# A change to a kernel

A Trainium2 kernel in Tile. Each change is traced through the code before it is run; then its result is given, and at the end why.

## The inputs

From the reference program:

~~~python
D_MODEL = 1024
BATCH = 1
SEQ = 256
DEPTH = 2
GRID_W = 64
CTX_LEN = 256
EPS = 1e-6
DIFF_HEADS = 6
DIFF_DH = 64
DIFF_QK = DIFF_HEADS * 2 * DIFF_DH
DIFF_V = DIFF_HEADS * 2 * DIFF_DH
FOURIER_GROUPS = 4
FOURIER_GC = 64
FOURIER_W = FOURIER_GROUPS * FOURIER_GC
EVEN_IN = 2 * DIFF_QK + DIFF_V + FOURIER_W
EVEN_MIX = DIFF_V + FOURIER_W
Q_BLOCK = 128
ROPE_BASE = 10000.0
ROPE_PAIRS = DIFF_DH // 4
CHUNK = 128
SGU_GROUPS = 8
SGU_GC = 128
SGU_W = SGU_GROUPS * SGU_GC
ODD_IN = 2 * SGU_W
PEER_HEADS = 8
N_KEYS = 128
N_EXPERTS = N_KEYS * N_KEYS
PEER_TOPK = 16
PEER_DQ = 256
PEER_HALF = PEER_DQ // 2
PEER_BLOCK = 128
N_EVEN = (DEPTH + 1) // 2
N_ODD = DEPTH // 2
kernel_name = 'hybrid_diffattn_fourier_sgu_peer_dit'
_drawn_inputs = setup_inputs
def setup_inputs(seed: int = 0) -> dict:
    key = jax.random.key(seed)
    ks = jax.random.split(key, 24)
    D = D_MODEL
    def nrm(k, shape, s):
        return jax.random.normal(k, shape, jnp.float32) * s
    return {
        'x': nrm(ks[0], (BATCH, SEQ, D), 1.0),
        'c': nrm(ks[1], (BATCH, D), 1.0),
        'ctx': nrm(ks[2], (BATCH, CTX_LEN, D), 1.0),
        'c_ctx': nrm(ks[3], (D,), 1.0),
        'ada_w': nrm(ks[4], (DEPTH, D, 6 * D), 0.5 * D ** -0.5),
        'ada_b': nrm(ks[5], (DEPTH, 6 * D), 0.02),
        'norm1_g': 1.0 + nrm(ks[6], (DEPTH, D), 0.02),
        'norm2_g': 1.0 + nrm(ks[7], (DEPTH, D), 0.02),
        'final_g': 1.0 + nrm(ks[8], (D,), 0.02),
        'even_w_in': nrm(ks[9], (N_EVEN, D, EVEN_IN), D ** -0.5),
        'even_w_out': nrm(ks[10], (N_EVEN, EVEN_MIX, D), EVEN_MIX ** -0.5),
        'diff_lambda': nrm(ks[11], (N_EVEN, 4, DIFF_DH), 0.1),
        'diff_norm_g': 1.0 + nrm(ks[12], (N_EVEN, 2 * DIFF_DH), 0.02),
        'odd_w_in': nrm(ks[13], (N_ODD, D, ODD_IN), D ** -0.5),
        'odd_b_in': nrm(ks[14], (N_ODD, ODD_IN), 0.02),
        'sgu_norm_g': 1.0 + nrm(ks[15], (N_ODD, SGU_W), 0.02),
        'sgu_w': nrm(ks[16], (N_ODD, SGU_GROUPS, CHUNK, CHUNK), 0.5 * CHUNK ** -0.5),
        'sgu_b': 1.0 + nrm(ks[17], (N_ODD, SGU_GROUPS, CHUNK), 0.02),
        'odd_w_out': nrm(ks[18], (N_ODD, SGU_W, D), SGU_W ** -0.5),
        'peer_wq': nrm(ks[19], (DEPTH, D, PEER_HEADS * PEER_DQ), D ** -0.5),
        'peer_keys': nrm(ks[20], (DEPTH, PEER_HEADS, 2, N_KEYS, PEER_HALF), PEER_HALF ** -0.5),
        'peer_u': nrm(ks[21], (DEPTH, N_EXPERTS, D), D ** -0.5),
        'peer_v': nrm(ks[22], (DEPTH, N_EXPERTS, D), 0.5),
    }
def setup_inputs(seed=0):
    import zlib
    import numpy as np
    out = dict(_drawn_inputs(seed))
    spreads = {}
    factors = {'norm1_g': 4.394,
     'norm2_g': 9.095,
     'final_g': 9.051,
     'diff_norm_g': 6.034,
     'odd_b_in': 7.672,
     'sgu_norm_g': 50.073,
     'sgu_b': 26.782}
    for name, (base, spread) in spreads.items():
        noise = np.random.default_rng([zlib.crc32(name.encode()), seed]).standard_normal(out[name].shape)
        drawn = base * np.exp(spread * noise) if base else spread * noise
        out[name] = jnp.asarray(drawn.astype(out[name].dtype))
    for name, factor in factors.items():
        out[name] = (out[name] * factor).astype(out[name].dtype)
    return out
~~~

## The kernel

This version passes the check below. Parts that the changes do not touch are left out, as marked.

~~~python
import math
from contextlib import ExitStack
import numpy as np
import concourse.bass as bass
import concourse.tile as tile
from concourse import mybir
from concourse._compat import with_exitstack
F32 = mybir.dt.float32
F32R = mybir.dt.float32r
F16 = mybir.dt.float16
I32 = mybir.dt.int32
U32 = mybir.dt.uint32
AF = mybir.ActivationFunctionType
OP = mybir.AluOpType
AX = mybir.AxisListType
PSUM = bass.MemoryType.PSUM
P = 128
D = 1024
KT = 8
T = 256
W = T + 2
LATE = 4
EPS = 1e-6
NEG = -3.0e38
LAM_INIT = 0.8 - 0.6 * math.exp(0.0)
C_NORM = 0
C_ADAB = C_NORM + 5 * 8
C_HEADG = C_ADAB + 2 * 48
C_BU = C_HEADG + 1
C_SGUG = C_BU + 8
C_END = C_SGUG + 8
K_PERM = 0
K_COS = K_PERM + 128
K_SIN = K_COS + 256
K_DFT = K_SIN + 256
K_CH = K_DFT + 1024
K_IOTA = K_CH + 256
K_END = K_IOTA + 128
K_ID = K_END
K_FOLD = K_ID + 128
RAW_BUFS = 4
HL_BUFS = 3
MIX_BUFS = 6
POOL_KT = 5
RT = 4
TB = 8
GSCALE = 16384.0
TAIL = "F0 s0 s1 s2 F1 s3 F2 F3 s4 fc u3 S t4 A n3 b d0 N S d1 v4 c1 u4 t5 c0 w00 v5 w11 w12 u5 n4 w06 w01 w03 n5 w13 S w04 w07 w16 w14 w05 w02 w15 w10 w17".split()
SGU = "V0 S V1 S R E0 E1 V2 S V3 S E2 E3 V4 S V5 S E4 E5 V6 S V7 S E6 E7 r m0 m1 U6 S G6 U7 S G7 N p0 x0 p1 x1 l0 p2 x2 l1 p3 x3 l2 w00 w10 p4 x4 l3 w01 w11 p5 x5 l4 w02 w12 p6 x6 l5 w03 w13 p7 x7 l6 w04 w14 l7 S w05 w15 w06 w16 w07 w17".split()
START = "Lc Lx M0 sc M1 M2 M3 M4 M5 sx ic ix b S M6 S rc nc2 nc1 nc0 rx nc6 nx1 nx2 nc3 M7 nx0 nx3 C0 S nx4 M8 S Dc0 M9 S Dx0 Q000 M10 nx5 S Q010 M11 nc4 M12 Q020 nx7 S nc5 M13 Q030 M14 nc7 M15 nx6 C1 Q100 S Lk Q110 Dx1 Dc1 a Q120 S Q021 Q130 Q121 Q001 S Q101 Q111 a S Q031 a a Q011 V0 Q131 a Q220 S Q200 a a K Q230 Q210 Q221 a S Q201 V1 a S Q231 S Q211 a V2".split()
HEADS = "k sum a turn ks a S score a q a rk a kc blend a qs values rq sc norm a S".split()
ADA_AT = list(range(68, 116, 6)) + list(range(132, 190, 4)) + list(range(190, 256, 2))
class Stream:
# ... lines 54 to 57 left out
        self.raw = {}
# ... lines 59 to 65 left out
        self.held = 1
        self.cur = 0
    def add(self, src, n, kind, pool=0):
        for i in range(n):
            self.specs.append((src[i], kind, pool))
    def load(self):
        while self.loaded < len(self.specs) and self.loaded < self.freed + RAW_BUFS:
            t = self.raw_pool.tile([P, 1024], F32, name="raw")
            self.nc.sync.dma_start(t, self.specs[self.loaded][0])
            self.raw[self.loaded] = t
            self.loaded += 1
    def _free(self, n):
        self.gone.add(n)
        while self.freed in self.gone:
            self.gone.remove(self.freed)
            self.freed += 1
        self.load()
    def _split(self, n):
        nc = self.nc
        raw = self.raw.pop(n)
        pool = self.hl_pools[self.specs[n][2]]
        hi = pool.tile([P, KT, P], F32R, name="whi")
        lo = pool.tile([P, KT, P], F32R, name="wlo")
# ... lines 89 to 115 left out
    def next(self):
        while callable(self.specs[self.pos][1]):
            self.pos += 1
        n = self.pos
        assert self.specs[n][1] == "split"
        if n not in self.hl:
            self.ahead()
        self.pos += 1
        self.cur = self.specs[n][2]
        return self.hl.pop(n)
    def next_raw(self):
        n = self.pos
        assert self.specs[n][1] == "raw"
        self.load()
        self.pos += 1
        return n, self.raw.pop(n)
@with_exitstack
def trunk(ctx, tc, a, out):
    nc = tc.nc
    ctx.enter_context(tc.manual_schedule())
    stat = ctx.enter_context(tc.tile_pool(name="stat", bufs=1))
    raws = ctx.enter_context(tc.tile_pool(name="raws", bufs=RAW_BUFS))
    hls = ctx.enter_context(tc.tile_pool(name="hls", bufs=HL_BUFS))
    ps = ctx.enter_context(tc.tile_pool(name="ps", bufs=2, space=PSUM))
    V, A_, G = nc.vector, nc.scalar, nc.gpsimd
    def mmb():
        return ps.tile([P, 512], F32, name="mm", bufs=2)
    def gb():
        return ps.tile([P, 512], F32, name="gg", bufs=2)
    def accb():
        return ps.tile([P, 512], F32, name="acc", bufs=4)
    S = Stream(nc, raws, hls)
# ... lines 148 to 160 left out
    def peer_specs(l):
        for i in range(2):
            S.add(a[f"wq{l}"][8 * i:8 * i + 8], 8, "split")
        for j, n in enumerate(("eu", "ev")):
            for i in range(128):
                S.add(a[f"{n}{l}"][i:i + 1], 1, "split")
                if l == 0 and i + 128 * j in ADA_AT:
                    S.add(a["ada1t"][ADA_AT.index(i + 128 * j):], 1, lambda u: ada.pair(u))
# ... lines 169 to 174 left out
    cT = stat.tile([P, KT, 2], F32, name="cT")
    A_.dma_start(cT, a["cT"])
    cols = stat.tile([P, C_END], F32, name="cols")
    x = stat.tile([P, KT, T], F32, name="x")
    ident = stat.tile([P, P], F32, name="ident")
    ones = stat.tile([P, 1], F32, name="ones")
    rep = stat.tile([P, P, RT], F16, name="rep")
    V.memset(ones, 1.0)
    mhalf = stat.tile([P, 2], F32, name="mhalf")
    V.memset(mhalf, -0.5)
    blocks = stat.tile([P, 96], F32, name="blocks")
    mod = stat.tile([P, 2, 48], F32, name="mod")
    sc1 = stat.tile([P, 8], F32, name="sc1")
    thi = stat.tile([P, KT, W], F32R, name="thi")
    tlo = stat.tile([P, KT, W], F32R, name="tlo")
    def ncol(i, n=1):
        return cols[:, i:i + n]
    cs = stat.tile([P, KT, 2], F32, name="cs")
    A_.activation(cs, cT, AF.Silu)
    def lin(p, unit, xhi, xlo, order=range(KT), first=True, last=True, n=T, passes=(0, 1, 2)):
        (whi, wlo), o = unit, p[:, :n]
        terms = (whi, xhi), (whi, xlo), (wlo, xhi)
        for j, k in enumerate(order):
            for i in passes:
                w, t = terms[i]
                nc.tensor.matmul(o, lhsT=w[:, k, :], rhs=t[:, k, :n], start=first and j == 0 and i == passes[0],
                                 stop=last and j == len(order) - 1 and i == passes[-1])
    def wide_part(o, part, act, kk, start, stop):
        (whi, wlo), (th, tl), k = part, act, kk % 4
        wh = whi[:, 2 * k:2 * k + 2, :].rearrange("p a c -> p (a c)")
        wl = wlo[:, 2 * k:2 * k + 2, :].rearrange("p a c -> p (a c)")
        nc.tensor.matmul(o, lhsT=th[:, kk, :], rhs=wh, start=start, stop=False, skip_group_check=True)
        nc.tensor.matmul(o, lhsT=th[:, kk, :], rhs=wl, start=False, stop=False, skip_group_check=True)
        nc.tensor.matmul(o, lhsT=tl[:, kk, :], rhs=wh, start=False, stop=stop, skip_group_check=True)
    def wide(outs, acts):
        for half in range(2):
            u = S.next()
            S.ahead()
            for k in range(4 * half, 4 * half + 4):
                for i, o in enumerate(outs):
                    wide_part(o, u, acts[i], k, k == 0 and i % 2 == 0, k == KT - 1 and i % 2 == 1)
    def sums(p, sq, first, last):
        for tt in range(2):
            nc.tensor.matmul(p[:, tt:tt + 1], lhsT=sq[:, tt * P:(tt + 1) * P], rhs=ones,
                             start=first and tt == 0, stop=last and tt == 1, skip_group_check=True)
    def inv_rms(pool, p, width):
        m = pool.tile([P, 4], F32, name="ir")
        V.tensor_scalar(m[:, 0:2], p[:, 0:2], 1.0 / width, EPS, op0=OP.mult, op1=OP.add)
        G.tensor_tensor(m[:, 2:4], m[:, 0:2], mhalf, op=OP.pow)
        return m[:, 2:4]
    def spread(r, bank=gb):
        p = bank()
        for tt in range(2):
            nc.tensor.matmul(p[:, tt * P:(tt + 1) * P], lhsT=r[:, tt:tt + 1].to_broadcast([P, P]), rhs=ident,
                             start=True, stop=True)
        return p[:, :T]
    class Norm:
        def __init__(self, pool, scale, shift, lag):
            self.pool, self.scale, self.shift, self.low, self.lag = pool, scale, shift, [], lag
            self.acc = pool.tile([P, T], F32, name="acc", bufs=1)
            both = shift[:, :, None].to_broadcast([P, KT, W - T])
            A_.activation(thi[:, :, T:], both, AF.Copy)
            V.tensor_tensor(tlo[:, :, T:], both, thi[:, :, T:].bitcast(F32), op=OP.subtract)
        def feed(self, k):
            sc = self.scale[:, k:k + 1]
            A_.activation(thi[:, k, :T], x[:, k, :], AF.Identity, scale=sc)
            self.low += [k]
            if len(self.low) > self.lag:
                self.lows(1)
            if not self.lag:
                self.square(k)
        def square(self, k):
            if k == 0:
                A_.activation(self.acc, x[:, k, :], AF.Square)
            else:
                sq = self.pool.tile([P, T], F32, name="sq", bufs=2)
                A_.activation(sq, x[:, k, :], AF.Square)
                (V if self.lag else G).tensor_tensor(self.acc, self.acc, sq, op=OP.add)
        def lows(self, n):
            for k in self.low[:n]:
                V.scalar_tensor_tensor(tlo[:, k, :T], x[:, k, :], self.scale[:, k:k + 1],
                                       thi[:, k, :T].bitcast(F32), op0=OP.mult, op1=OP.subtract)
            self.low = self.low[n:]
# ... lines 258 to 300 left out
        def total(self):
            p = gb()
            sums(p, self.acc, True, True)
            self.i = inv_rms(self.pool, p, D)
        def factor(self):
            self.r = self.pool.tile([P, T], F32, name="r", bufs=1)
            A_.activation(self.r, spread(self.i), AF.Copy)
        def scaled(self, k):
            t = self.pool.tile([P, T], F32, name="nt", bufs=6)
            V.scalar_tensor_tensor(t, x[:, k, :], self.scale[:, k:k + 1], self.r, op0=OP.mult, op1=OP.mult)
            return t
        def evict(self, p, i, evict):
            q = self.pool.tile([P, T + 1], F32, name="q")
            V.tensor_tensor(q[:, :T], p[i][:, :T], self.r, op=OP.mult)
            V.tensor_copy(q[:, T:], p[i][:, T:T + 1])
            evict(i, q[:, :T], q[:, T:])
    class LastNorm:
        def __init__(self, pool, g):
            self.pool, self.g, self.p = pool, g, gb()
            self.acc = [pool.tile([P, T], F32, name=f"acc{i}", bufs=1) for i in range(2)]
            self.o = pool.tile([P, KT, T], F32, name="fo", bufs=1)
            self.late = None
        def feed(self, k):
# ... lines 324 to 328 left out
            sq = self.pool.tile([P, T], F32, name="sq", bufs=4)
# ... lines 330 to 339 left out
        def end(self):
            p = spread(inv_rms(self.pool, self.p, D))
            r = self.pool.tile([P, T], F32, name="r", bufs=1)
            A_.activation(r, p, AF.Copy)
            for k in range(2):
                G.tensor_tensor(self.o[:, k, :], self.o[:, k, :], r, op=OP.mult)
            for k in (2, 3, 4, 5, 6, 7):
                V.scalar_tensor_tensor(self.o[:, k, :], x[:, k, :], self.g[:, k:k + 1], p, op0=OP.mult, op1=OP.mult)
                if k == 3:
                    self.store(2)
                    self.store(0)
                elif k % 2:
                    self.store(k - 1)
        def store(self, k):
            nc.sync.dma_start(out[:, k:k + 2, :], self.o[:, k:k + 2, :])
    class Ada:
        def __init__(self):
            self.n, self.done = 0, 0
        def folding(self, t):
            self.fold = t
            nc.sync.dma_start(t, a["consts"][:, K_FOLD:])
# ... lines 361 to 374 left out
        def pair(self, u):
            for j in range(2):
                self.add(u[:, 512 * j:512 * j + 512])
        def cols(self):
            o, n = 16 + 4 * self.done, 4 * (self.n // KT - self.done)
            r = blocks[:, :4 * n].rearrange("p (c b) -> p c b", b=4)
            p = gb()
            for b in range(4):
                nc.tensor.matmul(p[:, :n], lhsT=self.fold[:, 96 - 32 * b:224 - 32 * b], rhs=r[:, :, b],
                                 start=b == 0, stop=b == 3)
            V.tensor_tensor(mod.rearrange("p l c -> p (l c)")[:, o:o + n], p[:, :n], ncol(C_ADAB + o, n), op=OP.add)
            self.done = self.n // KT
    ada = Ada()
    class AdaLoads:
        def __init__(self, pool, bufs, lag, src):
            self.pool, self.bufs, self.lag, self.src = pool, bufs, lag, src
            self.tiles, self.loaded = {}, 0
            self.load(bufs)
        def load(self, upto):
            while self.loaded < min(upto, self.src.shape[0]):
                t = self.pool.tile([P, 512], F32, name="ada", bufs=self.bufs)
                nc.sync.dma_start(t, self.src[self.loaded])
                self.tiles[self.loaded] = t
                self.loaded += 1
        def step(self, n):
            for _ in range(n):
                if ada.n < self.src.shape[0]:
                    ada.add(self.tiles.pop(ada.n))
                    self.load(ada.n + self.bufs - self.lag)
    def mod_scale(o, sc, g):
        V.scalar_tensor_tensor(o, sc, 1.0, g, op0=OP.add, op1=OP.mult)
    def split_to(hi, lo, src):
        A_.activation(hi, src, AF.Copy)
        V.tensor_tensor(lo, src, hi.bitcast(F32), op=OP.subtract)
    def residual(nrm, d, p, gate):
        V.scalar_tensor_tensor(x[:, d, :], p, gate, x[:, d, :], op0=OP.mult, op1=OP.add)
        nrm.feed(d)
    with ExitStack() as mx:
        hst = ExitStack()
        hp = hst.enter_context(tc.tile_pool(name="m0h", bufs=1, side="right"))
        chi = hp.tile([P, KT, T], F32R, name="chi")
        clo = hp.tile([P, KT, T], F32R, name="clo")
        big = mx.enter_context(tc.tile_pool(name="m0", bufs=1))
        cst = big.tile([P, K_END], F32, name="cst")
        vt = big.tile([P, 4, 768], F32, name="vt")
        ft = big.tile([P, 2, 256], F32, name="ft")
        mhi = big.tile([P, KT, T], F32R, name="mhi")
        mlo = big.tile([P, KT, T], F32R, name="mlo")
        lamb = big.tile([P, 256], F32, name="lamb")
        ob = big.tile([P, 6, T], F32, name="ob")
        hg = big.tile([P, 1], F32, name="hg")
        with tc.tile_pool(name="m0n", bufs=2) as npl:
            xc = npl.tile([P, KT, T], F32, name="xc", bufs=1)
            A_.dma_start(cols, a["cols"])
            S.load()
            A_.dma_start(ident, a["consts"][:, K_ID:K_FOLD])
            sh = npl.tile([P, KT, 2], F32, name="sh", bufs=1)
            sc = npl.tile([P, KT, 2], F32, name="sc", bufs=1)
            b2 = npl.tile([P, 16, 2], F32, name="b2", bufs=1)
            xn = npl.tile([P, KT, T], F32, name="xn", bufs=1)
            csr = npl.tile([P, KT, 4], F32R, name="csr", bufs=1)
            A_.activation(csr[:, :, 0:2], cs, AF.Copy)
            V.tensor_tensor(csr[:, :, 2:4], cs, csr[:, :, 0:2].bitcast(F32), op=OP.subtract)
            rows = {}
            def modulation(n):
# ... lines 440 to 442 left out
                if c < 2:
                    m, u = S.next_raw()
                    u = u.rearrange("p (k c) -> p k c", k=2)
                    for k in range(2):
                        nc.tensor.matmul(rows[c][0:2, :], lhsT=cs[:, 2 * q + k, :], rhs=u[:, k, :],
                                         start=q == 0 and k == 0, stop=q == 3 and k == 1)
                    S._free(m)
                    return
                u = S.next()
                for k in range(2):
                    for j in range(2):
                        rhs = u[j].rearrange("p a b -> p (a b)")[:, k * 512:k * 512 + 512]
                        nc.tensor.matmul(rows[c][0:4, :], lhsT=csr[:, 2 * q + k, :], rhs=rhs,
                                         start=q == 0 and k == 0 and j == 0, stop=q == 3 and k == 1 and j == 1)
            def columns(half):
                w = 2 + 2 * half
                ar = npl.tile([4, 1024], F32, name="ar", bufs=1)
                A_.activation(ar[:w, 0:512], rows[2 * half][0:w, :], AF.Copy)
                A_.activation(ar[:w, 512:1024], rows[2 * half + 1][0:w, :], AF.Copy)
                p = gb()
                for n in range(8):
                    nc.tensor.transpose(p[:, w * n:w * n + w], ar[:w, n * P:(n + 1) * P], ident[0:w, 0:w])
                pv = p[:, :8 * w].rearrange("p (s c m) -> p s c m", s=2, m=w)
                k = slice(4 * half, 4 * half + 4)
                bias = b2.rearrange("p (s c) m -> p s c m", s=2)[:, :, k]
                for i, o in enumerate((sh, sc)):
                    V.tensor_tensor(o[:, k], pv[:, i, :, 0:2], bias[:, i], op=OP.add)
                    if half:
# ... lines 471 to 474 left out
            def square_sums(src):
                sq = npl.tile([P, KT, T], F32, name="sq")
                A_.activation(sq, src, AF.Square)
                for n in (4, 2, 1):
                    V.tensor_tensor(sq[:, :n, :], sq[:, :n, :], sq[:, n:2 * n, :], op=OP.add)
                return sq[:, 0, :]
            def inv(sq):
                p = gb()
                sums(p, sq, True, True)
                return inv_rms(npl, p, D)
            def rstd(r):
                t = npl.tile([P, T], F32, name="rstd")
                A_.activation(t, spread(r), AF.Copy)
                return t
            def normalize(eng, j, k):
                dst, src, r = ((xn, x, st.get("x")), (xc, xc, st.get("c")))[j]
                eng.tensor_tensor(dst[:, k, :], src[:, k, :], r, op=OP.mult)
            def modulate(half, js):
                late = []
                for j, src, hi, lo in (((0, xn, thi, tlo), (1, xc, chi, clo))[js],):
                    for k in range(4 * half, 4 * half + 4):
                        h = npl.tile([P, T], F32, name="h", bufs=4)
                        V.tensor_scalar(h, src[:, k, :], sc[:, k, j:j + 1], sh[:, k, j:j + 1],
                                        op0=OP.mult, op1=OP.add)
                        A_.activation(hi[:, k, :T], h, AF.Copy)
                        late.append((G if k % 2 else V, lo[:, k, :T], h, hi[:, k, :T].bitcast(F32)))
                        if len(late) > 2:
# ... lines 502 to 505 left out
            acts = ([(chi[:, :, i * P:(i + 1) * P], clo[:, :, i * P:(i + 1) * P]) for i in range(2)]
                    + [(thi[:, :, i * P:(i + 1) * P], tlo[:, :, i * P:(i + 1) * P]) for i in range(2)])
            def unit():
                u = S.next()
                S.ahead()
                return u
            def banked(banks):
                return [banks[i // 2][:, (i % 2) * 256:(i % 2) * 256 + 256] for i in range(len(acts))]
            def values_out(c, outs):
                for i in range(4):
                    A_.activation(vt[:, i, c * 256:(c + 1) * 256], outs[i], AF.Copy)
            def quarter(outs, part, i, half):
                for k in range(4 * half, 4 * half + 4):
                    wide_part(outs[i], part, acts[i], k, k == 0 and i % 2 == 0, k == KT - 1 and i % 2 == 1)
            S.pool_kt = 3
            st, done, outs, parts, left = {}, set(), {}, {}, {}
            for s in START:
                c, n = s[0], s[1:]
                if c == "L":
                    if n == "c": nc.sync.dma_start(xc, a["ctxT"])
                    if n == "x": nc.sync.dma_start(x, a["xT"])
                    if n == "k":
                        A_.dma_start(cst, a["consts"][:, :K_END])
                        A_.dma_start(lamb, a["lam"].to_broadcast([P, 256]))
                        ada.acc = lambda: big.tile([P, 512], F32, name="acca", bufs=1)
                        ada.turned = lambda: big.tile([P, 512], F32, name="turned", bufs=1)
                        ada.folding(big.tile([P, 224], F32, name="fold"))
# ... lines 533 to 586 left out
        tmp = mx.enter_context(tc.tile_pool(name="m0t", bufs=2))
        V.tensor_copy(rep, cst[:, K_IOTA:K_IOTA + P][:, :, None].to_broadcast([P, P, RT]))
        lw = big.tile([P, 4], F32, name="lw")
        lt = big.tile([P, 64], F32, name="lt")
# ... lines 591 to 599 left out
        def rope_a(src_ps):
            s = tmp.tile([P, T], F32, name="rs")
            A_.activation(s, src_ps, AF.Copy)
            c = tmp.tile([P, T], F32, name="rc")
            G.tensor_tensor(c, s, cst[:, K_COS:K_COS + T], op=OP.mult)
            return s, c
        def rope_b(sc, dst):
            s, c = sc
            p = gb()
            nc.tensor.matmul(p[:, :T], lhsT=cst[:, K_PERM:K_PERM + P], rhs=s, start=True, stop=True)
            m = tmp.tile([P, T], F32, name="rm")
            V.tensor_tensor(m, p[:, :T], cst[:, K_SIN:K_SIN + T], op=OP.mult)
            V.tensor_tensor(dst, m, c, op=OP.add)
        qk, ea, av, hs, hr = {}, {}, {}, {}, {}
        def scores_parts(h):
            qh, kh = qk.pop(h)
            pp = []
            z = tmp.tile([P, 20], F32, name="z")
            for i in range(4):
                m, qt = i // 2, i % 2
                p = accb()
                nc.tensor.matmul(p, lhsT=qh[m * 64:(m + 1) * 64, qt * P:(qt + 1) * P],
                                 rhs=kh[m * 64:(m + 1) * 64, :], start=True, stop=True)
                V.tensor_reduce(z[:, i:i + 1], p, axis=AX.X, op=OP.max)
                pp.append(p)
                yield
            V.tensor_scalar(z[:, 4:8], z[:, 0:4], -0.125, None, op0=OP.mult)
            E = []
            for i in range(4):
                e = tmp.tile([P, 512], F32, name="e", bufs=4)
# ... lines 630 to 632 left out
        def scores(h):
            for _ in scores_parts(h):
                pass
        def blend(h):
            z, E = ea.pop(h)
            V.reciprocal(z[:, 12:16], z[:, 8:12])
            V.tensor_scalar(z[:, 16:18], z[:, 14:16], nlam, None, op0=OP.mult)
            ea[h] = []
            for qt in range(2):
                e2 = tmp.tile([P, 512], F32, name="e2", bufs=1)
                V.tensor_scalar(e2, E[2 + qt], z[:, 16 + qt:17 + qt], None, op0=OP.mult)
                aa = tmp.tile([P, 512], F32, name="aa", bufs=2)
                V.scalar_tensor_tensor(aa, E[qt], z[:, 12 + qt:13 + qt], e2, op0=OP.mult, op1=OP.add)
                ea[h].append(aa)
        def turn(h):
            aT = tmp.tile([P, 4, T], F32, name="aT", bufs=1)
            for qt, aa in enumerate(ea.pop(h)):
                p = accb()
                for k in range(4):
                    nc.tensor.transpose(p[:, k * P:(k + 1) * P], aa[:, k * P:(k + 1) * P], ident)
                A_.activation(aT[:, :, qt * P:(qt + 1) * P], p.rearrange("p (k q) -> p k q", k=4), AF.Copy)
            av[h] = aT
        def values(h):
            aT = av.pop(h)
            p = accb()
            for k in range(4):
                nc.tensor.matmul(p[:, :T], lhsT=vt[:, k, h * P:(h + 1) * P], rhs=aT[:, k, :],
                                 start=k == 0, stop=k == 3)
            sq = tmp.tile([P, T], F32, name="osq")
            A_.activation(sq, p[:, :T], AF.Square)
            A_.activation(ob[:, h, :], p[:, :T], AF.Copy)
            hs[h] = sq
        def head_sum(h):
            pn = accb()
            sums(pn, hs.pop(h), True, True)
            hr[h] = inv_rms(tmp, pn, P)
        def head_norm(h):
            r = spread(hr.pop(h), accb)
            o2 = tmp.tile([P, T], F32, name="oo2")
            V.scalar_tensor_tensor(o2, ob[:, h, :], hg, r, op0=OP.mult, op1=OP.mult)
            split_to(mhi[:, h, :], mlo[:, h, :], o2)
        qs, kb = {}, {}
        def step(h, s):
            if s == "k":
                kb[h] = (mmb(), S.next())
                lin(kb[h][0][:, T:], kb[h][1], thi, tlo)
            elif s == "kc":
                lin(kb[h][0][:, 0:T], kb[h][1], chi, clo)
# ... lines 681 to 684 left out
            elif s == "sc":
                A_.activation(kh(h)[:, 0:T], kb[h][0][:, 0:T], AF.Copy)
            elif s == "q":
                p = mmb()
                lin(p[:, :T], S.next(), thi, tlo)
                qs[h] = p
            elif s == "qs":
                qs[h] = rope_a(qs[h][:, :T])
            elif s == "rq":
# ... lines 694 to 700 left out
                qf = tmp.tile([P, T], F32, name="qh")
# ... lines 702 to 731 left out
        def kh(h):
            if h not in khs:
                khs[h] = tmp.tile([P, 2 * T], F32, name="kh")
            return khs[h]
# ... lines 736 to 741 left out
        def fourier_in(half, i):
            if half not in part:
                part[half] = S.next()
            for k in range(4 * half, 4 * half + 4):
                wide_part(bank[:, i * 256:i * 256 + 256], part[half], acts[2 + i], k, k == 0 and i == 0,
                          k == KT - 1 and i == 1)
        def tail_step(s):
# ... lines 749 to 781 left out
            elif c == "f":
                assert {"F0", "F1", "F2", "F3"} <= have
                A_.activation(ft.rearrange("p t c -> p (t c)"), bank, AF.Copy)
                have.add("fc")
            elif c == "d":
                assert "fc" in have
                p = mmb()
                for tt in range(2):
                    nc.tensor.matmul(p, lhsT=ft[:, tt, n * P:(n + 1) * P],
                                     rhs=cst[:, K_DFT + tt * 512:K_DFT + tt * 512 + 512],
                                     start=tt == 0, stop=tt == 1)
                fx[n] = tmp.tile([P, 512], F32, name="fx")
                A_.activation(fx[n], p, AF.Copy)
            elif c == "c":
                p2 = mmb()
                for j in range(2):
                    nc.tensor.matmul(p2[:, :T], lhsT=cst[:, K_CH + j * P:K_CH + (j + 1) * P],
                                     rhs=fx[n][:, j * T:(j + 1) * T], start=j == 0, stop=j == 1)
                y = tmp.tile([P, T], F32, name="fy")
                A_.activation(y, p2[:, :T], AF.Copy)
                split_to(mhi[:, 6 + n, :], mlo[:, 6 + n, :], y)
                have.add("m%d" % (6 + n))
            elif c == "A":
                ada.cols()
                mod_scale(sc1, mod[:, 0, 32:40], ncol(C_NORM + 16, 8))
                ada.acc = ada.turned = mmb
            elif c == "N":
                assert {"F2", "F3", "A"} <= have
                hst.close()
                nrm = Norm(ln.enter_context(tc.tile_pool(name="ln", bufs=2, side="right")), sc1, mod[:, 0, 24:32], 0)
            elif c == "w":
# ... lines 813 to 819 left out
                wdone[d] += 1
                lin(*first[d], mhi, mlo, (k,), first=start, last=wdone[d] == 8)
                if wdone[d] == 8:
                    S.held = 1
# ... lines 824 to 829 left out
        S.held = 1
        for d in range(8):
            if d < 2:
                p, u = first[d]
            else:
# ... lines 835 to 837 left out
                lin(p, u, mhi, mlo)
            residual(nrm, d, p[:, :T], mod[:, 0, 16 + d:17 + d])
    def peer(layer, nrm, ln, last):
        with ExitStack() as px:
            lx = ExitStack()
            sm = lx.enter_context(tc.tile_pool(name="sm", bufs=1))
            i1T = sm.tile([P, T], F16, name="i1T")
            i2T = sm.tile([P, T], F16, name="i2T")
            gT = [sm.tile([P, T], F16, name=f"gT{i}") for i in range(2)]
            A = [lx.enter_context(tc.tile_pool(name="A0", bufs=1)).tile([P, 64, T], F32, name="A0"), None]
            rt = ExitStack()
            rp = rt.enter_context(tc.tile_pool(name="rp", bufs=1))
            sc = rp.tile([P, 2, 16, P], F32, name="sc")
            S.pool_kt = 0
            with tc.tile_pool(name="rq", bufs=2) as rq:
                for half in range(2):
                    qp = rq.tile([P, 8, T], F32, name="qp", bufs=1)
                    ku = rq.tile([P, 8, P], F32, name="ku", bufs=1)
                    A_.dma_start(ku.rearrange("p l k -> p (l k)"), a[f"keys{layer}"][half])
                    if half == 0:
                        late = nrm.products(LATE, lambda l, q, c: A_.activation(qp[:, l, :], q, AF.Identity, bias=c))
                    for l in range(0 if half else LATE, 8):
                        p = mmb()
                        u = S.next()
                        S.ahead()
                        lin(p, u, thi, tlo)
                        if half == 0 and l == LATE:
                            late()
                            ln.close()
                        A_.activation(qp[:, l, :], p[:, :T], AF.Copy)
                    for tt in range(2):
                        for g in range(2):
                            p = accb()
                            for j in range(4):
                                nc.tensor.matmul(p[:, j * P:(j + 1) * P],
                                                 lhsT=qp[:, g * 4 + j, tt * P:(tt + 1) * P],
                                                 rhs=ku[:, g * 4 + j, :], start=True, stop=True)
                            l0 = half * 8 + g * 4
                            A_.activation(sc[:, tt, l0:l0 + 4, :],
                                          p.rearrange("p (l k) -> p l k", l=4), AF.Copy)
                    S.ahead()
            def routing():
                Vv_ = rp.tile([P, 2, 16, 16], F32, name="V")
                I = rp.tile([P, 2, 16, 16], U32, name="I")
                If = rp.tile([P, 2, 16, 16], F32, name="If")
                cand = rp.tile([P, 8, 112], F32, name="cand")
                CV = rp.tile([P, 2, 8, 16], F32, name="CV")
                CI = rp.tile([P, 8, 16], U32, name="CI")
                ab = [rp.tile([P, 8, 16], I32, name=f"ab{i}") for i in range(4)]
                af = [rp.tile([P, 8, 16], F32, name=f"af{i}") for i in range(4)]
                sel = rp.tile([P, 8, 16], F32, name="sel")
                i16 = rp.tile([P, 16], F32, name="i16")
                V.tensor_copy(i16, rep[:, :16, 0])
                oh = rp.tile([P, 4, 16, 16], F32, name="oh")
                pick = [rp.tile([P, 2, 8, 16], F32, name=f"pick{i}") for i in range(2)]
                gt = rp.tile([P, 2, 8, 16], F32, name="gt")
                gs = rp.tile([P, 2, 8], F32, name="gs")
                gi = rp.tile([P, 2, 8], F32, name="gi")
                yield
                for tt in range(2):
                    for l in range(16):
                        s = sc[:, tt, l, :]
                        v, i = Vv_[:, tt, l], I[:, tt, l]
                        s2 = rp.tile([P, P], F32, name="s2", bufs=2)
# ... lines 902 to 905 left out
                        V.max_index(i[:, 8:16], v[:, 8:16], s2)
                        yield
                    V.tensor_copy(If[:, tt], I[:, tt])
                    Vv = Vv_[:, tt].rearrange("p (h s) k -> p h s k", s=2)
                    Iv = If[:, tt].rearrange("p (h s) k -> p h s k", s=2)
                    for lo_, n, nb in ((0, 4, 16), (4, 12, 4)):
                        o = cand[:, :, 0:64] if lo_ == 0 else cand[:, :, 64:112]
                        V.tensor_tensor(
                            o.rearrange("p h (a b) -> p h a b", b=nb),
                            Vv[:, :, 0, lo_:lo_ + n][:, :, :, None].to_broadcast([P, 8, n, nb]),
                            Vv[:, :, 1, 0:nb][:, :, None, :].to_broadcast([P, 8, n, nb]), op=OP.add)
                        yield
                    for h in range(8):
                        s = cand[:, h, :]
                        s2 = rp.tile([P, P], F32, name="s2", bufs=2)
# ... lines 921 to 924 left out
                        V.max_index(CI[:, h, 8:16], CV[:, tt, h, 8:16], s2[:, :112])
                        yield
                    ci = CI.bitcast(I32)
                    V.tensor_scalar(ab[0], ci, 4, None, op0=OP.logical_shift_right)
# ... lines 929 to 931 left out
                    V.tensor_scalar(sel, ci, 63.5, None, op0=OP.is_gt)
                    yield
                    V.scalar_tensor_tensor(af[2], ab[2], -12.0, ab[0], op0=OP.add, op1=OP.subtract)
                    V.tensor_tensor(af[2], af[2], sel, op=OP.mult)
# ... lines 936 to 938 left out
                    V.tensor_tensor(af[1], ab[1], af[3], op=OP.add)
                    yield
                    for s in range(2):
                        for hh in range(0, 8, 4):
                            sh = [P, 4, 16, 16]
                            V.tensor_tensor(oh, af[s][:, hh:hh + 4, :, None].to_broadcast(sh),
                                            i16[:, None, None, :].to_broadcast(sh), op=OP.is_equal)
                            yield
                            V.tensor_tensor(oh, oh, Iv[:, hh:hh + 4, s, :][:, :, None, :].to_broadcast(sh),
                                            op=OP.mult)
                            yield
                            V.tensor_reduce(pick[s][:, tt, hh:hh + 4], oh, axis=AX.X, op=OP.add)
                            yield
                V.tensor_tensor(gt, CV, CV[:, :, :, 0:1].to_broadcast([P, 2, 8, 16]), op=OP.subtract)
                A_.activation(gt, gt, AF.Exp)
                yield
                V.tensor_reduce(gs, gt, axis=AX.X, op=OP.add)
                V.reciprocal(gi, gs)
                V.scalar_tensor_tensor(gt.rearrange("p t h k -> p (t h) k"),
                                       gt.rearrange("p t h k -> p (t h) k"), GSCALE,
                                       gi.rearrange("p t h -> p (t h)")[:, :, None].to_broadcast([P, 16, 16]),
                                       op0=OP.mult, op1=OP.mult)
                yield
                yield
                for tt in range(2):
                    p = gb()
                    for j, src in enumerate((pick[0], pick[1], gt)):
                        nc.tensor.transpose(p[:, j * P:(j + 1) * P],
                                            src[:, tt].rearrange("p h k -> p (h k)"), ident)
                    for j, dst in enumerate((i1T, i2T, gT[0])):
                        A_.activation(dst[:, tt * P:(tt + 1) * P], p[:, j * P:(j + 1) * P], AF.Copy)
                    V.tensor_tensor(gT[1][:, tt * P:(tt + 1) * P], p[:, 2 * P:3 * P],
                                    gT[0][:, tt * P:(tt + 1) * P], op=OP.subtract)
                    yield
            def gphase(hf):
                todo = None
                for t0 in range(0, T, TB):
                    if todo:
                        mult_in(hf, *todo)
                    o2 = wsp.tile([P, P, TB], F16, name="o2")
                    o1 = wsp.tile([P, 64, TB], F16, name="o1", bufs=1)
                    for o, n, at, idx in ((o2, P, 0, i2T), (o1, 64, hf * 64, i1T)):
                        sh = [P, n, TB // RT, RT]
                        V.tensor_tensor(o.rearrange("p e (a b) -> p e a b", b=RT),
                                        rep[:, at:at + n, None, :].to_broadcast(sh),
                                        idx[:, t0:t0 + TB].rearrange("p (a b) -> p a b", b=RT)[:, None].to_broadcast(sh),
                                        op=OP.is_equal)
                    yield
                    og = [wsp.tile([P, 64, TB], F16, name=f"og{j}") for j in range(2)]
                    for j in range(2):
                        V.tensor_tensor(og[j], o1, gT[j][:, None, t0:t0 + TB].to_broadcast([P, 64, TB]), op=OP.mult)
                    todo = t0, o2, og
                    yield
                mult_in(hf, *todo)
                yield
            def mult_in(hf, t0, o2, og):
                pg = gb()
                pt = pg.rearrange("p (t i) -> p t i", i=64)
                for t in range(TB):
                    for j in range(2):
                        nc.tensor.matmul(pt[:, t, :], lhsT=o2[:, :, t], rhs=og[j][:, :, t], start=j == 0, stop=j == 1)
                av = A[hf][:, :, t0:t0 + TB]
                V.scalar_tensor_tensor(av, pt.rearrange("p t i -> p i t"), 1.0 / GSCALE, av, op0=OP.mult, op1=OP.mult)
            def run(gen, n):
                for _ in range(n):
                    if next(gen, "end") == "end":
                        return True
                return False
            def wsplit(i):
                split_to(thi[:, i % 8, :T], tlo[:, i % 8, :T], A[i // 64][:, i % 64, :])
            units = {}
            def y_mult(d, i):
                o = y[d // 2][:, (d % 2) * T:(d % 2) * T + T]
                w, e = (thi[:, i % 8, :T], tlo[:, i % 8, :T]), units[i]
                for j, (a_, b_) in enumerate(((0, 0), (0, 1), (1, 0))):
                    nc.tensor.matmul(o, lhsT=e[a_][:, d, :], rhs=w[b_], start=i == 0 and d % 2 == 0 and j == 0,
                                     stop=i == 127 and d % 2 == 1 and j == 2, skip_group_check=True)
            r = routing()
            g0 = gphase(0)
            for i in range(128):
                if i == 64:
                    while not run(r, 1):
                        pass
                    rt.close()
                    wsp = px.enter_context(tc.tile_pool(name="wsp", bufs=2, side="right"))
                    A[1] = px.enter_context(tc.tile_pool(name="A1", bufs=1, side="right")).tile([P, 64, T], F32, name="A1")
                p = accb() if i < 120 else mmb()
                u = S.next()
                S.ahead()
                lin(p[:, :T], u, thi, tlo)
                if i == 127:
                    while not run(g0, 1):
# ... lines 1031 to 1037 left out
            for i in range(128):
                if i == 61:
                    while not run(g1, 1):
                        pass
                    if layer == 0:
                        f = wsp.tile([P, P, TB], F16, name="o2").rearrange("p a b -> p (a b)").bitcast(F32)
                        ada.folding(f[:, :224])
                if i == 62:
                    lx.close()
                    if layer == 0:
                        S.hl_pools[1] = mixer1.enter_context(tc.tile_pool(name="hlm", bufs=MIX_BUFS))
                units[i] = S.next()
                S.ahead()
                if i < 126:
                    wsplit(i + 2)
                if i < 128 - last:
                    for d in range(8):
                        y_mult(d, i)
                    del units[i]
                if i < 61:
                    run(g1, 1 if i % 12 else 2)
            if layer == 0:
                ada.cols()
            def tail():
                for b in range(4):
                    for d in range(2 * b, 2 * b + 2):
                        for i in range(128 - last, 128):
                            y_mult(d, i)
                    for d in range(2 * b, 2 * b + 2):
                        yield d, y[b][:, (d % 2) * T:(d % 2) * T + T], mod[:, layer, 40 + d:41 + d]
            return tail
    mixer1 = ExitStack()
    tail = peer(0, nrm, ln, 2)
    S.pool_kt = POOL_KT
    with mixer1 as mx:
        big = mx.enter_context(tc.tile_pool(name="m1", bufs=1))
        tmp = mx.enter_context(tc.tile_pool(name="m1t", bufs=2))
        ut = big.tile([P, 8, T], F32, name="ut")
        vv = big.tile([P, 2, 1024], F32, name="vv")
        vn = big.tile([P, 2, 1024], F32, name="vn")
        st1 = big.tile([P, 2, 4], F32, name="st1")
        rv = big.tile([P, 4], F32, name="rv")
        mod_scale(sc1, mod[:, 1, 8:16], ncol(C_NORM + 8, 8))
        nrm = Norm(tmp, sc1, mod[:, 1, 0:8], KT)
        for d, p, g in tail():
            residual(nrm, d, p, g)
        def u_late(d, q, c):
            b = tmp.tile([P, 1], F32, name="ub")
            V.tensor_tensor(b, c, ncol(C_BU + d), op=OP.add)
            A_.activation(ut[:, d, :], q, AF.Gelu_apprx_tanh, bias=b)
        rest = nrm.products(6, u_late)
        bvb = big.tile([P, 1024], F32, name="bvb")
        A_.dma_start(bvb, a["bv"].to_broadcast([P, 1024]))
        bsb = big.tile([P, 8, P], F32, name="bsb")
        A_.dma_start(bsb.rearrange("p g c -> p (g c)"), a["bs"].to_broadcast([P, 1024]))
        wsT = big.tile([P, 8, P], F32, name="wsT")
        A_.dma_start(wsT.rearrange("p g c -> p (g c)"), a["sgu_wT"][0])
        mhi = big.tile([P, KT, T], F32R, name="m1hi")
        mlo = big.tile([P, KT, T], F32R, name="m1lo")
        mod_scale(sc1, mod[:, 1, 32:40], ncol(C_NORM + 24, 8))
        ln = ExitStack()
        have, vb, uu, mm, first, wdone = set(), {}, {}, {}, {}, [0, 0]
        def step1(s):
# ... lines 1101 to 1116 left out
            elif c == "E":
                cc, tt = n // 2, n % 2
                assert "V%d" % (2 * cc + 1) in have
                z = tmp.tile([P, 256], F32, name="z")
                V.tensor_tensor(z, vb[cc][:, tt * 256:tt * 256 + 256], bvb[:, cc * 256:(cc + 1) * 256], op=OP.add)
                vc = vv[:, tt, cc * 256:(cc + 1) * 256]
                A_.activation(vc, z, AF.Gelu_apprx_tanh)
                A_.activation(vn[:, tt, cc * 256:(cc + 1) * 256], vc, AF.Square, accum_out=st1[:, tt, cc:cc + 1])
            elif c == "r":
                assert all("E%d" % i in have for i in range(8))
# ... lines 1127 to 1129 left out
            elif c == "m":
                assert "r" in have
                V.tensor_scalar(vn[:, n, :], vv[:, n, :], rv[:, 2 + n:3 + n], None, op0=OP.mult)
            elif c == "U":
                assert "V7" in have and (n == 6 or "U6" in have)
                uu[n] = mmb()
                lin(uu[n], S.next(), thi, tlo)
            elif c == "G":
                A_.activation(ut[:, n, :], uu[n][:, :T], AF.Gelu_apprx_tanh, bias=ncol(C_BU + n))
            elif c == "N":
                assert "U7" in have
                nrm = Norm(ln.enter_context(tc.tile_pool(name="ln", bufs=2, side="right")), sc1, mod[:, 1, 24:32], 0)
            elif c == "p":
                assert {"m0", "m1"} <= have
                p = accb()
                for i in range(2):
                    nc.tensor.matmul(p[:, i * P:(i + 1) * P], lhsT=vn[:, i, n * P:(n + 1) * P], rhs=wsT[:, n, :],
                                     start=True, stop=True)
                mm[n] = p
            elif c == "x":
                assert "R" in have and (n < 6 or "G%d" % n in have)
                s_ = tmp.tile([P, 2, P], F32, name="s")
# ... lines 1152 to 1154 left out
                q = tmp.tile([P, T], F32, name="m", bufs=3)
                G.tensor_tensor(q, s_.rearrange("p n c -> p (n c)"), ut[:, n, :], op=OP.mult)
                A_.activation(mhi[:, n, :], q, AF.Copy)
                mm[n] = q
                assert n < 3 or "l%d" % (n - 3) in have
# ... lines 1160 to 1162 left out
            elif c == "w":
# ... lines 1164 to 1170 left out
                wdone[d] += 1
                lin(*first[d], mhi, mlo, (k,), first=start, last=wdone[d] == 8)
                if wdone[d] == 8:
                    S.held = 1
            else:
                assert 0, s
            have.add(s)
        for s in SGU:
            step1(s)
        assert "N" in have and wdone == [8, 8]
        S.held = 1
        for d in range(8):
            if d < 2:
                p = first[d][0]
            else:
                p = mmb()
                lin(p, unit(), mhi, mlo)
            residual(nrm, d, p[:, :T], mod[:, 1, 16 + d:17 + d])
    tail = peer(1, nrm, ln, 2)
    with tc.tile_pool(name="fin", bufs=2) as fin:
        nrm = LastNorm(fin, ncol(C_NORM + 32, 8))
        for d, p, g in tail():
            residual(nrm, d, p, g)
        nrm.end()
    assert S.pos == len(S.specs)
def _shape_constants():
    c = np.zeros((P, K_FOLD + 224), np.float32)
    c[:, K_ID:K_ID + P] = np.eye(P)
    c[:, K_FOLD + 96:K_FOLD + 128] = np.tile(np.eye(32), (4, 1))
    perm = np.zeros((P, P))
    for m in range(2):
        for i in range(64):
            q, r = divmod(i, 16)
            s = m * 64 + (q ^ 1) * 16 + r
            perm[s, m * 64 + i] = -1.0 if q % 2 == 0 else 1.0
    c[:, K_PERM:K_PERM + P] = perm
    rows = T // 64
    rr = np.repeat(np.arange(rows, dtype=np.float32), 64)
    cc = np.tile(np.arange(64, dtype=np.float32), rows)
# ... lines 1210 to 1213 left out
    c[:, K_COS:K_COS + T] = np.tile(np.cos(ang).T, (2, 1))
    c[:, K_SIN:K_SIN + T] = np.tile(np.sin(ang).T, (2, 1))
# ... lines 1216 to 1227 left out
def _units(w):
    n = w.shape[1] // P
    return np.ascontiguousarray(w.reshape(KT, P, n, P).transpose(2, 1, 0, 3)).reshape(n, P, 1024)
def _wide(w):
    n = w.shape[1] // 256
    return np.ascontiguousarray(w.reshape(2, 4, P, n, 256).transpose(3, 0, 2, 1, 4)).reshape(2 * n, P, 1024)
def _long(w, c=1024):
    n = w.shape[1] // c
    return np.ascontiguousarray(w.reshape(KT, P, n, c).transpose(2, 0, 1, 3)).reshape(KT * n, P, c)
def _cols(v):
    return np.asarray(v).reshape(-1, P).T
# ... lines 1239 to 1275 left out
def _cols_tokens(t):
    return np.ascontiguousarray(t.reshape(T, KT, P).transpose(2, 1, 0))
def kernel(**inputs):
# ... lines 1279 to 1283 left out
    for n, v in arrays.items():
        aps[n] = nc.dram_tensor(f"in_{n}", v.shape, mybir.dt.from_np(v.dtype), kind="ExternalInput").ap()
    out = nc.dram_tensor("out_0_dram", (P, KT, T), F32, kind="ExternalOutput").ap()
# ... lines 1287 to 1292 left out
~~~

## The check

Each version is built for the chip and then run in the instruction-level simulator with its race detector on. The run must end, and the outputs must be finite and agree with the reference within bounds. A version can fail by a data race, a semaphore race, a deadlock, NaN or inf, wrong values, a read of memory that it has not written, or a refusal by the build. The simulator fills memory that was never written with NaN and refuses most reads of bytes that still belong to an earlier tile. Tile gives a tile its slot at its first write; tiles of one tag take their slots in the order in which the code first writes them, while other ready work may be reordered; a deadlock over slots is found when the kernel is built.

## Change 1, to the kernel above

~~~diff
--- before.py
+++ after.py
@@ -993,12 +993,12 @@
                 yield
             def mult_in(hf, t0, o2, og):
                 pg = gb()
-                pt = pg.rearrange("p (t i) -> p t i", i=64)
+                pt = pg.rearrange("p (i t) -> p i t", t=TB)
                 for t in range(TB):
                     for j in range(2):
-                        nc.tensor.matmul(pt[:, t, :], lhsT=o2[:, :, t], rhs=og[j][:, :, t], start=j == 0, stop=j == 1)
+                        nc.tensor.matmul(pt[:, :, t], lhsT=o2[:, :, t], rhs=og[j][:, :, t], start=j == 0, stop=j == 1)
                 av = A[hf][:, :, t0:t0 + TB]
-                V.scalar_tensor_tensor(av, pt.rearrange("p t i -> p i t"), 1.0 / GSCALE, av, op0=OP.mult, op1=OP.mult)
+                V.scalar_tensor_tensor(av, pt, 1.0 / GSCALE, av, op0=OP.mult, op1=OP.mult)
             def run(gen, n):
                 for _ in range(n):
                     if next(gen, "end") == "end":
@@ -1007,12 +1007,15 @@
             def wsplit(i):
                 split_to(thi[:, i % 8, :T], tlo[:, i % 8, :T], A[i // 64][:, i % 64, :])
             units = {}
-            def y_mult(d, i):
-                o = y[d // 2][:, (d % 2) * T:(d % 2) * T + T]
-                w, e = (thi[:, i % 8, :T], tlo[:, i % 8, :T]), units[i]
-                for j, (a_, b_) in enumerate(((0, 0), (0, 1), (1, 0))):
-                    nc.tensor.matmul(o, lhsT=e[a_][:, d, :], rhs=w[b_], start=i == 0 and d % 2 == 0 and j == 0,
-                                     stop=i == 127 and d % 2 == 1 and j == 2, skip_group_check=True)
+            def y_mult(i, halves=range(2)):
+                w = thi[:, i % 8, :T], tlo[:, i % 8, :T]
+                e = [u.rearrange("p k c -> p (k c)") for u in units[i]]
+                for n, (a_, b_) in enumerate(((0, 0), (1, 0), (0, 1))):
+                    for tt in range(2):
+                        for h in halves:
+                            nc.tensor.matmul(y[2 * h + tt], lhsT=w[a_][:, tt * P:tt * P + P],
+                                             rhs=e[b_][:, 512 * h:512 * h + 512],
+                                             start=i == 0 and n == 0, stop=i == 127 and n == 2)
             r = routing()
             g0 = gphase(0)
             for i in range(128):
@@ -1051,20 +1054,25 @@
                 if i < 126:
                     wsplit(i + 2)
                 if i < 128 - last:
-                    for d in range(8):
-                        y_mult(d, i)
+                    y_mult(i)
                     del units[i]
                 if i < 61:
                     run(g1, 1 if i % 12 else 2)
             if layer == 0:
                 ada.cols()
-            def tail():
-                for b in range(4):
-                    for d in range(2 * b, 2 * b + 2):
-                        for i in range(128 - last, 128):
-                            y_mult(d, i)
-                    for d in range(2 * b, 2 * b + 2):
-                        yield d, y[b][:, (d % 2) * T:(d % 2) * T + T], mod[:, layer, 40 + d:41 + d]
+            def tail(ys):
+                ys = [t.rearrange("p (t c) -> p t c", t=2) for t in ys]
+                for h in range(2):
+                    for i in range(128 - last, 128):
+                        y_mult(i, (h,))
+                    A_.activation(ys[h][:, 0], y[2 * h], AF.Copy)
+                    V.tensor_copy(ys[h][:, 1], y[2 * h + 1])
+                for h in range(2):
+                    for d in range(4 * h, 4 * h + 4):
+                        p = gb()
+                        for tt in range(2):
+                            nc.tensor.transpose(p[:, tt * P:tt * P + P], ys[h][:, tt, d % 4 * P:d % 4 * P + P], ident)
+                        yield d, p[:, :T], mod[:, layer, 40 + d:41 + d]
             return tail
     mixer1 = ExitStack()
     tail = peer(0, nrm, ln, 2)
@@ -1079,7 +1087,7 @@
         rv = big.tile([P, 4], F32, name="rv")
         mod_scale(sc1, mod[:, 1, 8:16], ncol(C_NORM + 8, 8))
         nrm = Norm(tmp, sc1, mod[:, 1, 0:8], KT)
-        for d, p, g in tail():
+        for d, p, g in tail([vn[:, i, :] for i in range(2)]):
             residual(nrm, d, p, g)
         def u_late(d, q, c):
             b = tmp.tile([P, 1], F32, name="ub")
@@ -1189,7 +1197,7 @@
     tail = peer(1, nrm, ln, 2)
     with tc.tile_pool(name="fin", bufs=2) as fin:
         nrm = LastNorm(fin, ncol(C_NORM + 32, 8))
-        for d, p, g in tail():
+        for d, p, g in tail([fin.tile([P, 1024], F32, name=f"ys{i}") for i in range(2)]):
             residual(nrm, d, p, g)
         nrm.end()
     assert S.pos == len(S.specs)
~~~

### Trace

1. Hunks in diff order.
 - `mult_in`: the view of the `gg` bank changes from `(t i)` to `(i t)` with t=8. The matmul output becomes `pt[:, :, t]` (64 fp32 at step 8), and the DVE op reads `pt` directly.
 - `y_mult`: the signature becomes `(i, halves)`. The stationary operand is now a 128-token slice of `thi`/`tlo` and the moving operand is 512 columns of the unit. The outputs are the whole banks `y[2*h+tt]`.
 - Loop and `tail(ys)`: one `y_mult(i)` per trip. The tail finishes units 126 and 127 per half, copies four banks to SBUF, then transposes through `gb()` banks and yields `p[:, :T]`.
 - Mixer 1 call: `ys` are the two rows of `vn`.
 - Final call: `ys` are two new `fin` tiles, tags `ys0` and `ys1`, [P,1024] F32.

2. `mult_in` shapes. `pg` is [P,512] and 64*8 = 512, so `pt` is [P,64,8]. For t=0 the output is columns 0,8,...,504; for t=3 it is 3,11,...,507; for t=7 it is 7,...,511. `og[j][:, :, t]` gives 64 moving columns, matching the 64 outputs. The DVE op has `av = A[hf][:, :, t0:t0+8]` as [P,64,8], which equals `pt` in index order (i, t). The old code reached the same order through `"p t i -> p i t"`. Values land where they did before.

3. Do the interleaved columns break accumulation? For each t, j=0 has `start=True` and j=1 adds straight after it. The start of t=1 clears the written-bits of the whole bank, those of t=0 included, but not the data, and t=0 receives no further matmul. The Trainium skill's PSUM page says that a strided output sets bits only on the columns it addresses. So j=1 of t=1 finds its own 64 bits set and adds, while columns of t=0 keep their data. The same page warns that non-contiguous PSUM patterns slow matmuls, which costs time only. All 512 columns are written before the read.

4. `y_mult` algebra. The old form contracted over the unit's partitions: `e[a_][:, d, :]` stationary and `w[b_]` moving, giving [d column, token]. The new form uses `w[a_][:, tt*P:tt*P+P]` stationary and `rhs=e[b_][:, 512*h:...]` moving, giving [token, d column]. Flattening `"p k c -> p (k c)"` puts output block d at d*128, so h=0 holds d 0..3 and h=1 holds d 4..7. The terms (0,0),(1,0),(0,1) are hi*hi, w-lo*e-hi and w-hi*e-lo, the same three products. `units[i]` is the (hi, lo) pair that `lin` also unpacks, each tile [P,KT,P] F32R.

5. Operand legality. The stationary is 128 columns. The moving operand is 512, at the limit, and the output is 512 fp32, exactly one 2 KiB bank. Both operands are F32R, as in `wide_part`. `thi` has rows of 258 elements, and slices 0:128 and 128:256 stay clear of the shift columns at 256. Nothing is refused here on the printed rules.

6. Accumulation groups in `y`. For i=0, n=0 the order is tt=0: y[0], y[2]; tt=1: y[1], y[3]. Each has `start=True` once. The old condition needed one start per shared bank; the bank now has a single full-width group, so one start each is right. For i=64 all 12 matmuls have start and stop false. For i=127, n=2 each bank gets its stop. In the tail, h=0 runs i=126 and 127 into y[0], y[1]; then h=1 into y[2], y[3]. Each bank therefore sees i = 0..127 exactly once. The definition of `y` is in a left-out line; the old indices `y[d // 2]` for d=0..7, with 512 columns used, show four entries of full width.

7. Is first-write order 0,2,1,3 a slot trouble in `acc` (4 bufs)? Four tiles want four slots, and earlier `accb()` tiles of the unit loop (i < 120) are evicted before. No fifth `acc` tile is requested between the first and fourth writes. It closes.

8. Are `thi` slots 6 and 7 overwritten before the tail reads them? `wsplit(i + 2)` last runs at i=125, filling slot 127%8=7; slot 6 holds 126. Constructing `Norm` writes only `thi[:, :, T:]` and `tlo[:, :, T:]`. `feed(k)` writes `thi[:, k, :T]`, but the generator issues all of the `y_mult` calls before its first yield, so those writes follow in program order and Tile orders the write after the read. Units 126 and 127 stay in `units` (`del` only for i < 126), and nothing in the tail calls `S.next`.

9. Eviction. `A_.activation(ys[h][:, 0], y[2 * h], AF.Copy)` and `V.tensor_copy(ys[h][:, 1], y[2 * h + 1])` read different banks, both fp32 into SBUF. Meanwhile TensorE goes on in y[2], y[3], two other banks. No bank is shared between engines at once.

10. Transposes. `d % 4 * P` parses as (d%4)*P. For d=0: columns 0:128 of `ys[0]`; d=3: 384:512; d=7: 384:512 of `ys[1]`. The input is [token, d column] with `ident`, and the output [d column, token] goes to columns tt*128, so `p[:, :T]` is the old layout. Both halves of `ys[h]` are written before any transpose. The second transpose's bit clear leaves the first's data. `residual` then reads one PSUM tensor and `x` in SBUF, a legal pair. The gate `mod[:, layer, 40+d]` is unchanged.

11. Slots of `gg` (2 bufs) in the last tail. `LastNorm` makes `self.p = gb()` and keeps it until `end`. Can the eight transpose tiles starve? The feed lines are left out, so when `self.p` is first written is not visible. If early: p0 takes one slot, `self.p` the other, and p1 takes the slot that `residual` 0 frees. If late: p0 and p1 hold both, and `self.p` waits for p0, whose only reader, the DVE residual, precedes it. Neither wait needs a later instruction. Slots come from a free pool, so the long-lived `self.p` does not block a rotation. In `end`, `spread` takes the slot freed by p7. No cycle is visible.

12. `gg` in the layer 0 tail: `ada.cols()` has read its bank before, g1 is exhausted at i=61, and `Norm` with lag KT calls neither `square` nor `gb` in `feed`. Two slots rotate over residual reads.

13. `vn` as scratch. It is created in `m1` before the call, [P,2,1024]; `vn[:, i, :]` rearranges to [P,2,512]. Its next writers are the `E` squares and the `m` step, later in program order on the same tile, hence ordered after the transposes. Their reads follow their own writes. `ut` and `vv` are untouched. The older owners of those bytes are closed before `m1` opens.

14. `fin` growth: two tags with bufs=2 at 4 KiB is 16 KiB. The A0 and A1 tiles of 64 KiB each are already closed by then, as are the `rp`, `wsp` and mixer pools, so space is far from the limit.

15. Weighing: no fault followed from any hunk. The riskiest access is the transposes' use of the `gg` tag beside the held `self.p`; it closes because `residual(nrm, d, p, g)` is the last reader of each `p` and is issued before the next transpose. Next is the strided group in `mult_in`, closed by `start=j == 0` with its partner immediately after. The forecast is that the version runs and agrees with the reference; the remaining doubt lies in the left-out `LastNorm.feed` and in the definition of `y`.

Verdict before the run: it passes the check (chance of passing: 90 in 100).

### Result

The version passed the check.

## Why change 1 passed

A near version deadlocked:

~~~text
DeadlockException: Deadlock detected!
Tile raw_12052 (needed by I-12066, InstActivation from kernel.py::1068) is waiting for a slot of tag 'raw' (without tag= or offset=, a tile's tag is its name) of pool 'raws' (bufs=4); all of that tag's slots are held by raw_11981, raw_12001, raw_12021, raw_12027.
If the tiles on a line above must be live at the same time, raise bufs= for their tag or give some of them another tag.
  line 1295, in kernel: with tile.TileContext(nc) as tc:
~~~

From that version to this one:

~~~diff
--- before.py
+++ after.py
@@ -1061,6 +1061,6 @@
             if layer == 0:
                 ada.cols()
-            def tail():
-                ys = [raws.tile([P, 1024], F32, name="raw").rearrange("p (t c) -> p t c", t=2) for _ in range(2)]
+            def tail(ys):
+                ys = [t.rearrange("p (t c) -> p t c", t=2) for t in ys]
                 for h in range(2):
                     for i in range(128 - last, 128):
@@ -1088,5 +1088,5 @@
         mod_scale(sc1, mod[:, 1, 8:16], ncol(C_NORM + 8, 8))
         nrm = Norm(tmp, sc1, mod[:, 1, 0:8], KT)
-        for d, p, g in tail():
+        for d, p, g in tail([vn[:, i, :] for i in range(2)]):
             residual(nrm, d, p, g)
         def u_late(d, q, c):
@@ -1198,5 +1198,5 @@
     with tc.tile_pool(name="fin", bufs=2) as fin:
         nrm = LastNorm(fin, ncol(C_NORM + 32, 8))
-        for d, p, g in tail():
+        for d, p, g in tail([fin.tile([P, 1024], F32, name=f"ys{i}") for i in range(2)]):
             residual(nrm, d, p, g)
         nrm.end()
~~~

The easiest place to break is the home of the two `ys` buffers, because the tail runs while the weight stream has already prefetched.

`Stream.load` runs `while ... self.loaded < self.freed + RAW_BUFS` with `RAW_BUFS = 4`, so unfreed units can hold every slot of tag `raw`. The stream moves on only through `_free`, as a unit is split or a raw one is released. The tail calls neither `S.next` nor `S.ahead`.

The near version took `ys` from `raws.tile([P, 1024], F32, name="raw")`. Its message says that `raw_12052`, needed by I-12066 (an `InstActivation`), waits while `raw_11981`, `raw_12001`, `raw_12021` and `raw_12027` hold all 4 slots. Its line 1068, counted from the hunk headers, is `A_.activation(ys[h][:, 0], y[2 * h], AF.Copy)`. The holders are likely mixer 1's prefetched weights, so this is likely the layer 0 tail: after layer 1 no units remain. Their consumers come after the transposes that need `ys`.

Here `tail([vn[:, i, :] for i in range(2)])` borrows a `bufs=1` tile whose own writers, `E` and `m`, come later. The last call uses `fin.tile([P, 1024], F32, name=f"ys{i}")`, with tags of its own. Neither draws on tag `raw`. The slot rule comes from the message, and the 4-unit prefetch from the code.

On a chip. No chip run of this version is shown, and a pass in the simulator leaves that open.

The trace in hindsight. The forecast was right. Step 13 decided it: `vn` is idle scratch until the `E` squares, which are issued after the tail. Step 14 covers the `fin` tiles: 2 tags of 2 slots of 4 KiB make 16 KiB. Neither step compares this home with the full `raw` ring, the risk that the near version ran into.

Step 7 and step 6 rest on the left-out definition of `y`, and step 11 on the left-out lines of `LastNorm.feed`. The pass settles for the simulator the doubts about the four `acc` banks, the `gg` slots beside `self.p`, and the space.

To carry over. When a change needs scratch in a kernel with a prefetching stream, check that the scratch does not share the stream's tag: the prefetch may hold every slot until consumers that come after the scratch's own use.
